# Modulated block with gated recurrence, latent attention and output projection

A Trainium2 kernel in Tile, and a series of changes to it. Each change is traced through the code, then its result is given.

The kernel reduces the conditioning vector `c` against rows of `ada` on the Vector engine (for column 16 on the Tensor engine) into shift, scale and gate columns of `mod`, then modulates the sixteen row blocks of `x` and projects them with float32r matmuls split into high and low parts, apart from 24 early F32 projections of block 0. Blocks are taken in the four `CHUNKS`, and partial projections stay in the `slot` tiles between chunks. The modulated blocks below `KZ` = 4 carry a factor `ib`, the root of the mean square, and their sums are multiplied by `rb`, its reciprocal, when chunk 2 begins. The recurrent branch, the latent attention and the gated output projection follow. Instructions on the sync queue keep program order, while the rest is ordered by reads and writes of tiles, by the slots of each tag and by `issue_after` edges.

## The inputs

The reference program's inputs, by name, type and shape:

~~~text
x: float32 [1, 512, 2048]
c: float32 [1, 2048]
positions: int32 [1, 512]
w_ada: float32 [1, 2048, 6144]
b_ada: float32 [1, 6144]
w_in: float32 [1, 2048, 4160]
conv_w: float32 [1, 4, 1024]
conv_b: float32 [1, 1024]
w_rg_a: float32 [1, 16, 64, 64]
b_rg_a: float32 [1, 1024]
w_rg_x: float32 [1, 16, 64, 64]
b_rg_x: float32 [1, 1024]
lru_lambda: float32 [1, 1024]
q_a_norm: float32 [1, 512]
w_uq: float32 [1, 512, 1536]
kv_a_norm: float32 [1, 512]
w_ukv: float32 [1, 512, 2048]
q_norm_nope: float32 [1, 128]
q_norm_rope: float32 [1, 64]
k_norm_nope: float32 [1, 128]
k_norm_rope: float32 [1, 64]
w_out: float32 [1, 2048, 2048]
~~~

## The kernel

This version passes the check below. Parts that the changes do not touch are left out, as marked.

~~~python
import itertools
import math
from contextlib import ExitStack, nullcontext
import numpy as np
import concourse.bass as bass
import concourse.bacc as bacc
import concourse.tile as tile
from concourse import mybir
from concourse.bass_utils import run_bass_kernel_spmd
F32 = mybir.dt.float32
F32R = mybir.dt.float32r
BF16 = mybir.dt.bfloat16
I32 = mybir.dt.int32
AF = mybir.ActivationFunctionType
ALU = mybir.AluOpType
AX = mybir.AxisListType
P = 128
S = 512
D = 2048
NK = D // P
NT = S // P
CHUNKS = ((0, 2), (2, 2), (4, 5), (9, 7))
KRS = ((0, 4), (4, 5), (9, 7))
EPS = 1e-6
MLA_H = 8
WIDE = (3, 2, 2)
NARROW = (6, 3, 3)
NPRE = 1
NPOST = 2
NU = 24
NS = 8
NRB = 8
GROUP = (4, 2, 1, 1)
RSTEPS = {1: 4, 2: 5, 3: 6, 4: 12, 5: 14, 6: 14, 7: 15, 8: 15}
MORDER = tuple(range(8)) + tuple(range(20, 24)) + tuple(range(16, 20)) + tuple(range(8, 16)) + tuple(range(24, 32))
TK = (7, 10, 10, 10, 10)
GSTART = 20
XSTEPS = (36, 40)
P0 = 8
SETUP = (2, 6)
WARM = (6, 0)
SQ_V = (1, 3, 5, 7)
EV_V = (2, 5, 8, 17)
NACC = 6
GRATE = 1.1
BANKS = dict(u=(0, 1, 3), f=(2,), sc=(4, 5), tp=(6,), op=(6,), tq=(7,), oa=(2, 3, 0, 1, 7, 4, 5, 6))
QUOTA = (13, 6, 5, 6, 10)
MAGIC = 12582912.0
C_BADA, C_CW, C_CB, C_BA, C_BX, C_LAM, C_QA, C_KVA, NVEC = 0, 48, 80, 88, 96, 104, 112, 116, 120
R_QN, R_KN, R_QR, R_KR, R_IF, R_ID, R_MK, NROW = 0, 128, 256, 320, 384, 416, 544, 672
TWO_PI = 2.0 * math.pi
def _cut(v, q):
    return round(v / q) * q
# ... lines 54 to 56 left out
def _mod2pi(v):
    return v - round(v / TWO_PI) * TWO_PI
C20, C8 = _mod2pi(2.0 ** 20), _mod2pi(256.0)
C20H, C8H = _cut(C20, 2.0 ** -9), _cut(C8, 2.0 ** -9)
INV_FREQ = np.array([
# ... lines 62 to 70 left out
def body(ctx, nc, tc, a):
    V, G, A, PE, DMA = nc.vector, nc.gpsimd, nc.scalar, nc.tensor, nc.sync
    last_tab = [None]
    def act(out, in_, func, **kw):
        return A.activation(out=out, in_=in_, func=func, **kw)
    def tab(out, in_, func, **kw):
        if last_tab[0] is None:
            i = act(out, in_, func, **kw)
        else:
            with tc.issue_after(last_tab[0]):
                i = act(out, in_, func, **kw)
        last_tab[0] = i.ins if hasattr(i, "ins") else i
        return i
    def stt(out, in0, scalar, in1, op0, op1, **kw):
        return V.scalar_tensor_tensor(out=out, in0=in0, scalar=scalar, in1=in1, op0=op0, op1=op1, **kw)
    mark = [None]
    def behind():
        return tc.issue_after(mark[0]) if mark[0] is not None else nullcontext()
    def ins_of(i):
        return i.ins if hasattr(i, "ins") else i
    def ts(o, i, s1, s2, o0, o1=None):
        if s2 is None:
            return V.tensor_scalar(out=o, in0=i, scalar1=s1, scalar2=None, op0=o0)
        return V.tensor_scalar(out=o, in0=i, scalar1=s1, scalar2=s2, op0=o0, op1=o1)
    def tt(o, x, y, op):
        return V.tensor_tensor(out=o, in0=x, in1=y, op=op)
    def split(hi, lo, src):
        act(hi, src, AF.Copy)
        return tt(lo, src, hi.bitcast(F32), ALU.subtract)
    def mm(out, lhsT, rhs, start, stop, **kw):
        return PE.matmul(out=out, lhsT=lhsT, rhs=rhs, start=start, stop=stop, **kw)
    def mm3(out, wh, wl, xh, xl, start, stop, **kw):
        mm(out, wh, xh, start, False, **kw)
        mm(out, wh, xl, False, False, **kw)
        mm(out, wl, xh, False, stop, **kw)
    def cols(i):
        return slice(i * P, (i + 1) * P)
    def mm_hi(out, wh, c0, xs, start, **kw):
        for i, (xh, xl) in enumerate(xs):
            mm(out, wh[:, cols(c0 + i)], xh, start and i == 0, False, **kw)
            mm(out, wh[:, cols(c0 + i)], xl, False, False, **kw)
    def mm_lo(out, wl, c0, xs, stop, **kw):
        for i, (xh, _) in enumerate(xs):
            last = mm(out, wl[:, cols(c0 + i)], xh, False, stop and i == len(xs) - 1, **kw)
        return last
    def mm3s(out, wh, wl, xs, start, stop):
        mm_hi(out, wh, 0, xs, start)
        mm_lo(out, wl, 0, xs, stop)
    def run(gen):
        for _ in gen:
            pass
    ctx.enter_context(tc.manual_schedule(engines={mybir.EngineType.SP}))
    cst = ctx.enter_context(tc.tile_pool(name="cst", bufs=1))
    pj = ctx.enter_context(tc.tile_pool(name="pj", bufs=1))
    big = ctx.enter_context(tc.tile_pool(name="big", bufs=1))
    psp = ctx.enter_context(tc.tile_pool(name="psp", bufs=1, space=bass.MemoryType.PSUM))
    wctx = ExitStack()
    WT = ("wraw", "whi", "wlo")
    wpool = [[wctx.enter_context(tc.tile_pool(name=t, bufs=1)) for t in WT], 2 * S, WIDE]
    p1ctx = ExitStack()
    p1 = p1ctx.enter_context(tc.tile_pool(name="p1", bufs=1))
    cyc = {}
    def banks(**kinds):
        for kind, lst in kinds.items():
            cyc[kind] = itertools.cycle(lst)
    def bank(kind, name):
        return psp.tile([P, S], F32, tag=f"b{next(cyc[kind])}", name=name)
    banks(mm=(0, 1, 2, 3, 4, 5), aux=(6, 7))
    def pjt(n, dt=F32, name=None):
        return pj.tile([P, S], dt, tag=f"pj{n}", name=name or f"pj{n}")
    def bigt(n, name, dt=F32):
        return big.tile([P, 2, S], dt, tag=f"B{n}", name=name)
    raws = itertools.cycle((None, None, None, 16, 17))
    def wtile(tag, name, dt=F32R):
        pools, n, bufs = wpool
        i = WT.index(tag)
        return pools[i].tile([P, n], dt, tag=tag, name=name, bufs=bufs[i])
    def wraw():
        n = next(raws) if wpool[1] > S and extra_raw[0] else None
        return wtile("wraw", "wraw", F32) if n is None else bigt(n, "wraw").rearrange("p k s -> p (k s)")
    extra_raw = [True]
    wlast = [None]
    def wload(src, n, after=None):
        raw = wraw()
        DMA.dma_start(out=raw[:, :n], in_=src)
        hi, lo = wtile("whi", "whi"), wtile("wlo", "wlo")
        act(hi[:, :n], raw[:, :n], AF.Copy)
        with tc.issue_after(after) if after is not None else nullcontext():
            wlast[0] = ins_of(tt(lo[:, :n], raw[:, :n], hi[:, :n].bitcast(F32), ALU.subtract))
        return hi, lo
    NB = 18
    vec = cst.tile([P, NVEC], F32, name="vec")
    row = cst.tile([P, NROW], F32, name="row")
    pos_i = cst.tile([P, NT], I32, name="pos_i")
    ident = row[:, R_ID:R_ID + P]
    ones = cst.tile([P, P], F32, name="ones")
    mhalf = cst.tile([P, 8], F32, name="mhalf")
    mod = cst.tile([P, 48], F32, name="mod")
    modh = cst.tile([P, 48], F32, name="modh")
    rl = cst.tile([P, 2, 2, NT], F32, name="rl")
    qtab = cst.tile([P, 2, NT, 64], F32, name="qtab")
    ktab = pjt(33, F32, "ktab").rearrange("p (f i c) -> p f i c", f=2, i=NT)
    sp8 = cst.tile([P, 8], F32, name="sp8")
    nsp8 = cst.tile([P, 8], F32, name="nsp8")
    kst_h = cst.tile([P, S], F32R, name="kst_h")
    kst_l = cst.tile([P, S], F32R, name="kst_l")
    ccol = p1.tile([P, NK], F32, name="ccol")
    A.dma_start(out=ccol, in_=a["ccol"])
    c4i = bigt(6, "c4i").rearrange("p k s -> p (k s)")[0:4, :S + 4]
    A.dma_start(out=c4i, in_=a["c4i"])
    c4, id4 = c4i[:, :S], c4i[:, S:]
    V.memset(ones, 1.0)
    V.memset(mhalf, -0.5)
    def rsq(out, ss, scale, n):
        G.tensor_scalar(out=out, in0=ss, scalar1=scale, scalar2=EPS, op0=ALU.mult, op1=ALU.add)
        G.tensor_tensor(out=out, in0=out, in1=mhalf[:, :n], op=ALU.pow)
    cb = p1.tile([P, 4, S], F32, name="cb")
    ch, cl = (pjt(9 + i, F32R, f"c4{n}")[0:4] for i, n in enumerate("hl"))
    sel = pjt(11, F32R, "sel")[0:4].rearrange("p (q o) -> p q o", q=4)
    junk = p1.tile([P, S], BF16, name="junk")
    V.memset(junk, 1.0)
    banks(cps=(0, 1, 2, 3), mr=(4, 5), un=(6, 4, 5, 0, 1, 2, 3), aux=(7,))
    junk_ps = bank("aux", "junk_ps")
    pe_last = [None]
    def chain(f):
        with tc.issue_after(pe_last[0]) if pe_last[0] is not None else nullcontext():
            i = f()
        pe_last[0] = ins_of(i)
        return i
    def warm(n):
        for _ in range(n):
            chain(lambda: mm(junk_ps, junk[:, :P], junk, True, True))
    xt = {}
    xn = [0]
    def xslot(name):
        n = xn[0]
        xn[0] += 1
        return pjt((36, 37, 34, 35)[n % 4], F32, name)
    def xload(k, keep=False):
        xt[k] = pjt(34 + k, F32, f"x{k}") if keep else xslot(f"x{k}")
        DMA.dma_start(out=xt[k], in_=a["x"][k])
    ttr_last = [None]
    def ttr(t, cv, j, first, last):
        with behind():
            ttr_last[0] = V.tensor_tensor_reduce(
                out=t, in0=t, in1=cv, op0=ALU.mult, op1=ALU.add, scale=1.0,
                scalar=vec[:, C_BADA + j:C_BADA + j + 1] if first else modh[:, j:j + 1],
                accum_out=(mod if last else modh)[:, j:j + 1])
    def ada(j, parts=(4,)):
        t = p1.tile([P, 4, S], F32, tag="ada", name="ada", bufs=3)
        n0 = 0
        for w in parts:
            c = slice(n0, n0 + w)
            DMA.dma_start(out=t[:, c], in_=a["ada"][j][:, n0 * S:(n0 + w) * S].rearrange("p (k s) -> p k s", k=w))
            ttr(t[:, c], cb[:, c], j, n0 == 0, n0 + w == 4)
            n0 += w
            yield
    def setup_rope():
        t2 = bigt(NK - 1, "rt")
        rt = [t2[:, i] for i in range(2)]
        tmp = lambda nm: rt["abcde".index(nm) // 4][:, cols("abcde".index(nm) % 4)]
        posf = cst.tile([P, NT], F32, name="posf")
        V.tensor_copy(out=posf, in_=pos_i)
        ang, nn, n2, xx, kk = tmp("a"), tmp("b"), tmp("c"), tmp("d"), tmp("e")
        for i in range(NT):
            ts(ang[:, i * 32:(i + 1) * 32], row[:, R_IF:R_IF + 32], posf[:, i:i + 1], None, ALU.mult)
        def rnd(o, i, s):
            ts(o, i, s, MAGIC, ALU.mult, ALU.add)
            ts(o, o, -MAGIC, None, ALU.add)
        def fma(o, i, s, o2):
            stt(o, i, s, o2, ALU.mult, ALU.add)
        rnd(nn, ang, 1.0 / 256.0)
        fma(ang, nn, -256.0, ang)
        rnd(n2, nn, 1.0 / 4096.0)
        fma(nn, n2, -4096.0, nn)
        ts(xx, n2, C20H, None, ALU.mult)
        fma(xx, nn, C8H, xx)
        rnd(kk, xx, 1.0 / TWO_PI)
        for c in (P1C, P2C, P3C):
            fma(xx, kk, -c, xx)
        fma(xx, n2, C20 - C20H, xx)
        fma(xx, nn, C8 - C8H, xx)
        rnd(kk, ang, 1.0 / TWO_PI)
        for c in (P1C, P2C, P3C):
            fma(ang, kk, -c, ang)
        tt(xx, xx, ang, ALU.add)
        rnd(kk, xx, 1.0 / TWO_PI)
        for c in (P1C, P2C, P3C):
            fma(xx, kk, -c, xx)
        ts(xx, xx, 3.1415925, -3.1415925, ALU.min, ALU.max)
        sn, cs = nn, n2
        tab(sn, xx, AF.Sin)
        tab(cs, xx, AF.Sin, scale=0.5)
        tt(cs, cs, cs, ALU.mult)
        ts(cs, cs, -2.0, 1.0, ALU.mult, ALU.add)
        sm = (128 + 64) ** -0.5
        ts(row[:, R_QN:R_QN + P], row[:, R_QN:R_QN + P], sm, None, ALU.mult)
        ts(row[:, R_QR:R_QR + 64], row[:, R_QR:R_QR + 64], sm, None, ALU.mult)
        for t, g0 in ((qtab, R_QR), (ktab, R_KR)):
            for f, sc in enumerate((cs, sn)):
                for hf in range(2):
                    gv = row[:, g0 + 32 * hf:g0 + 32 * hf + 32].rearrange("p (o c) -> p o c", o=1)
                    tt(t[:, f, :, 32 * hf:32 * hf + 32], sc.rearrange("p (i c) -> p i c", i=NT),
                       gv.broadcast_to([P, NT, 32]), ALU.mult)
    def setup_sp():
        lam = vec[:, C_LAM:C_LAM + 8]
        tmp = lambda nm: cst.tile([P, 8], F32, name="sp" + nm)
        ab, s, y, y2, acc, rc = (tmp(x) for x in "abcdef")
        ts(rc, lam, -1.0, None, ALU.mult)
        tt(ab, lam, rc, ALU.max)
        tab(s, ab, AF.Sigmoid, scale=-1.0)
        ts(rc, s, -1.0, 2.0, ALU.mult, ALU.add)
        V.reciprocal(out=rc, in_=rc)
        tt(y, s, rc, ALU.mult)
        tt(y2, y, y, ALU.mult)
        V.memset(acc, 1.0 / 17.0)
        for kx in range(7, -1, -1):
            tt(acc, acc, y2, ALU.mult)
            ts(acc, acc, 1.0 / (2 * kx + 1), None, ALU.add)
        tt(acc, acc, y, ALU.mult)
        ts(rc, lam, -1.0, 0.0, ALU.mult, ALU.max)
        ts(rc, rc, 8.0, None, ALU.mult)
        stt(sp8, acc, 16.0, rc, ALU.mult, ALU.add)
        ts(nsp8, sp8, -1.0, None, ALU.mult)
    ss8 = p1.tile([P, 8], F32, name="ss8")
    sqj, sqv = (bigt(n, "sqj").rearrange("p k s -> p (k s)") for n in (15, 14))
    def xsq(n):
        i, j = n // 2, n % 2
        t = bigt((2, 3, 8, 9, 10, 11, 12, 13)[n], "xtok").rearrange("p k s -> p (k s)")
        DMA.dma_start(out=t, in_=a["xtok"][i][:, j * 1024:(j + 1) * 1024])
        s = ss8[:, j * 4 + i:j * 4 + i + 1]
        if n in SQ_V:
            with behind():
                V.tensor_tensor_reduce(out=sqv, in0=t, in1=t, op0=ALU.mult, op1=ALU.add, scale=1.0, scalar=0.0,
                                       accum_out=s)
        else:
            act(sqj, t, AF.Square, accum_out=s)
    hh, hl = {}, {}
    KT0 = CHUNKS[0][1]
    XR, GR, QC, KVC, GA, KR = 0, 8, 16, 20, 24, 32
    wu = [pjt(24 + i, F32, "wu") for i in range(NU // 4)]
    def wu_load(n):
        DMA.dma_start(out=wu[n], in_=a["winu"][n])
    m0 = [bigt(4 + q, "m0").rearrange("p k s -> p (k s)").rearrange("p (b f) -> p b f", b=8) for q in range(2)]
    for q in range(4):
        DMA.dma_start(out=m0[q // 2][:, 4 * (q % 2):4 * (q % 2) + 4], in_=a["ada0"][:, 4 * q:4 * q + 4])
    xt[0] = pjt(30, F32, "x0")
    DMA.dma_start(out=xt[0], in_=a["x"][0])
    wu_load(0)
    DMA.dma_start(out=vec, in_=a["vec"])
    wu_load(1)
    A.dma_start(out=ident, in_=a["row"][:, R_ID:R_ID + P])
    tab(ccol, ccol, AF.Silu)
    V.tensor_copy(out=sel, in_=id4.rearrange("p (q o) -> p q o", o=1).broadcast_to([4, 4, P]))
    tab(c4, c4, AF.Silu)
    V.tensor_copy(out=ch, in_=c4)
    tt(cl, c4, ch.bitcast(F32), ALU.subtract)
    tab(p1.tile([P, 1], F32, name="sqrt0"), ones[:, 0:1], AF.Sqrt)
    warm(WARM[0])
    mr_ps, m0_ps = bank("mr", "mr_ps"), bank("mr", "m0_ps")
    for b in range(NK):
        if b and b % 4 == 0:
            warm(WARM[1])
        chain(lambda: mm(mr_ps[0:1, 0:P], ccol[:, b:b + 1], m0[b // 8][:, b % 8], b == 0, b == NK - 1))
    mrow = pjt(12, F32, "mrow")[0:1, 0:P]
    V.tensor_copy(out=mrow, in_=mr_ps[0:1, 0:P])
    chain(lambda: mm(m0_ps[:, 0:1], mrow, ones[0:1, 0:1], True, True))
    ts(vec[:, 16:32], vec[:, 16:32], 1.0, None, ALU.add)
    tt(mod[:, 16:17], m0_ps[:, 0:1], vec[:, 16:17], ALU.add)
    xs0 = pjt(31, F32, "xs0")
    mark[0] = ins_of(ts(xs0, xt[0], mod[:, 16:17], None, ALU.mult))
    cps = [bank("cps", "cb_ps") for _ in range(4)]
    def spread(r):
        for q in range(4):
            chain(lambda: mm(cps[q], sel[:, q], r, r is ch, r is cl))
    def proj_raw(n):
        ps = bank("un", "pu")
        chain(lambda: mm(ps, wu[n // 4][:, cols(n % 4)], xs0, True, True))
        with behind():
            if n in EV_V:
                V.tensor_copy(out=slot[MORDER[n]], in_=ps)
            else:
                act(slot[MORDER[n]], ps, AF.Copy)
    slot = {m: pjt(m) for m in MORDER[:NU]}
    spread(ch)
    for n in range(NU - NRB):
        if n % 2 == 0 and n < 14:
            xsq(n // 2)
        if n in (2, 6, 10, 13):
            wu_load({2: 2, 6: 3, 10: 4, 13: 5}[n])
        proj_raw(n)
        if not n:
            spread(cl)
            with behind():
                for q in range(4):
                    if q % 2:
                        V.tensor_copy(out=cb[:, q], in_=cps[q])
                    else:
                        act(cb[:, q], cps[q], AF.Copy)
        if n == 13:
            xsq(7)
    shift0 = ada(0, (3, 1))
    vx, yx, tx, rx = (p1.tile([P, NT], F32, name=n) for n in ("vx", "yx", "tx", "rx"))
    tt(vx, ss8[:, 0:4], ss8[:, 4:8], ALU.add)
    ts(vx, vx, 1.0 / D, EPS, ALU.mult, ALU.add)
    V.reciprocal(out=tx, in_=vx)
    tab(yx, tx, AF.Sqrt)
    tt(tx, yx, yx, ALU.mult)
    stt(tx, tx, -0.5, vx, ALU.mult, ALU.mult)
    stt(rx, tx, 1.5, yx, ALU.add, ALU.mult)
    ix = p1.tile([P, NT], F32, name="ix")
    mark[0] = ins_of(tt(ix, vx, rx, ALU.mult))
    def spread_col(ps, col):
        for i in range(NT):
            chain(lambda: mm(ps[:, cols(i)], col[:, i:i + 1].broadcast_to([P, P]), ident, True, True))
    ib_ps = bank("aux", "ib_ps")
    spread_col(ib_ps, ix)
    run(shift0)
    ib = bigt(7, "ib")[:, 0]
    rb = p1.tile([P, S], F32, name="rb")
    for n in range(NU - NRB, NU):
        proj_raw(n)
    act(ib, ib_ps, AF.Copy)
    KZ = sum(CHUNKS[1])
    def make_h(k):
        if 0 < k < KT0:
            yield from ada(16 + k, (2, 2))
            yield from ada(k, (2, 2))
        x, sc, sh = xt[k], mod[:, 16 + k:17 + k], mod[:, k:k + 1]
        t = bigt(k, f"h{k}", F32R)
        hh[k], hl[k] = t[:, 0], t[:, 1]
        if k < KZ:
            if k:
                act(x, x, AF.Copy, scale=sc)
                stt(x, ib, sh, x, ALU.mult, ALU.add)
            else:
                stt(x, ib_ps, sh, xs0, ALU.mult, ALU.add)
            act(hh[k], x, AF.Copy)
            i = tt(hl[k], x, hh[k].bitcast(F32), ALU.subtract)
            if k < KT0:
                mark[0] = wlast[0] = ins_of(i)
        else:
            stt(x, x, sc, rb, ALU.mult, ALU.mult)
            act(hh[k], x, AF.Identity, bias=sh)
            stt(hl[k], x, sh, hh[k].bitcast(F32), ALU.add, ALU.subtract)
        yield
    rows = [f + k for k in range(KT0, NK) for f in (16, 0)]
    tiles, loaded, summed = [], [0], [0]
    def row_load():
        j = rows[loaded[0]]
        if j >= 16:
            xload(j - 16)
        tiles.append(p1.tile([P, 4, S], F32, tag="ada", name="ada", bufs=3))
        DMA.dma_start(out=tiles[-1], in_=a["ada"][j].rearrange("p (k s) -> p k s", k=4))
        loaded[0] += 1
    def row_sums(n, tie=None):
        while summed[0] < n:
            row_load()
            mark[0] = wlast[0] if tie is None else tie
            j = rows[summed[0]]
            ttr(tiles.pop(0), cb, j, True, True)
            summed[0] += 1
            if j < 16:
                run(make_h(j))
    NCH = len(CHUNKS)
    slot.update({m: pjt(m) for m in range(33) if m not in slot})
    def evac(ci, m, ps):
        if ci == 0:
            act(slot[m], ps, AF.Copy)
        else:
            tt(slot[m], ps, slot[m], ALU.add)
    def hs(ci):
        k0, kc = CHUNKS[ci]
        return [(hh[k], hl[k]) for k in range(k0, k0 + kc)]
    def kept(ci, m, p):
        if ci == 2:
            tt(p, slot[m], rb, ALU.mult)
        elif ci:
            act(p, slot[m], AF.Copy)
    def store(ci, m, p):
        n = MORDER.index(m)
        if ci == 2 and n < NU:
            act(slot[m], p, AF.Identity, bias=b0[:, n:n + 1])
        else:
            act(slot[m], p, AF.Copy)
    def proj_group(ci, ms, src, ks):
        kc = len(ks)
        xs = [(hh[k], hl[k]) for k in ks]
        ps = [bank("mm", "pp") for _ in ms]
        for m, p in zip(ms, ps):
            kept(ci, m, p)
        kw = dict(skip_group_check=ci > 0)
        wh, wl = wload(src, len(ms) * kc * P)
        for i, p in enumerate(ps):
            mm_hi(p, wh, i * kc, xs, not ci, **kw)
        for i, m in enumerate(ms):
            mm_lo(ps[i], wl, i * kc, xs, True, **kw)
            store(ci, m, ps[i])
    def proj_stream(ci, ms, src, ks, ahead):
# ... lines 470 to 474 left out
        for j, k in enumerate(ks):
# ... lines 476 to 479 left out
            for n in range(len(ms) // 4):
                wh, wl = wload(src[j, n], 4 * P, None if k else mark[0])
                q = range(4 * n, 4 * n + 4)
                for i in q:
                    with tc.issue_after(tail[0]) if end and tail[0] is not None else nullcontext():
                        mm_hi(ps[i], wh, i % 4, x, not ci and j == 0, **kw)
                    if end:
                        tail[0] = ins_of(mm_lo(ps[i], wl, i % 4, x, True, **kw))
                        store(ci, ms[i], ps[i])
                if not end:
                    for i in q:
                        mm_lo(ps[i], wl, i % 4, x, False, **kw)
            if ci:
                ahead(k, tie)
    def proj_last(n, kind, parts):
        ps = bank(kind, "pp")
        kc = CHUNKS[LC][1]
        for k0, k1 in parts:
            wh, wl = wload(a[f"win{LC}"][n, :, k0 * P:k1 * P], (k1 - k0) * P)
            mm3s(ps, wh, wl, hs(LC)[k0:k1], k0 == 0, k1 == kc)
            if k1 == kc:
                evac(LC, MORDER[n], ps)
            yield
    def proj_kr(ci):
        k0, kc = KRS[ci]
        xs = [(hh[k], hl[k]) for k in range(k0, k0 + kc)]
        ps = bank("mm", "pk")
        raw = wraw()
        DMA.dma_start(out=raw[:, :kc * 64], in_=a[f"wkr{ci}"])
        hl_ = wtile("whi", "wkhl")
        w3 = hl_[:, :kc * P].rearrange("p (k h c) -> p k h c", k=kc, h=2)
        r3 = raw[:, :kc * 64].rearrange("p (k c) -> p k c", k=kc)
        act(w3[:, :, 0], r3, AF.Copy)
        tt(w3[:, :, 1], r3, w3[:, :, 0].bitcast(F32), ALU.subtract)
        if ci == 1:
            tt(slot[KR], slot[KR], rb, ALU.mult)
        for i, (h, l) in enumerate(xs):
            mm(ps, hl_[:, cols(i)], h, i == 0, False)
            mm(ps, hl_[:, cols(i)], l, False, i == kc - 1)
        evac(ci, KR, ps)
    NCH = len(CHUNKS)
    LC = NCH - 1
    def first_ahead(k):
        if k:
            xload(k)
            run(make_h(k))
    run(make_h(0))
    rb_ps, sh_ps = bank("un", "rb_ps"), bank("un", "sh_ps")
    spread_col(rb_ps, rx)
    act(rb, rb_ps, AF.Copy)
    chain(lambda: mm(sh_ps[:, 0:P], mod[:, 0:1].broadcast_to([P, P]), ident, True, True))
    shrow = p1.tile([P, P], F32, name="shrow")
    act(shrow, sh_ps[:, 0:P], AF.Copy)
    banks(mm=(0, 1, 2, 3, 4, 5, 6, 7))
    proj_stream(0, MORDER[NU:NU + NS], a["wins0"], (0, 1), first_ahead)
    row_sums(1)
    b0 = p1.tile([P, NU], F32, name="b0")
    row_sums(2)
    def bias0():
        for n0 in range(0, NU, 8):
            n1 = min(NU, n0 + 8)
            t = bigt(13 + n0 // 8, "w0t").rearrange("p k s -> p (k s)")
            DMA.dma_start(out=t[:, :(n1 - n0) * P], in_=a["w0t"][:, n0 * P:n1 * P])
            with behind():
                for n in range(n0, n1):
                    c = cols(n - n0)
                    V.tensor_tensor_reduce(out=t[:, c], in0=t[:, c], in1=shrow, op0=ALU.mult, op1=ALU.add,
                                           scale=1.0, scalar=0.0, accum_out=b0[:, n:n + 1])
            yield
    def ahead(k, tie):
        row_sums(RSTEPS[k], tie)
        if k >= 5:
            next(bias, None)
    bias = bias0()
    ks = tuple(range(1, sum(CHUNKS[1])))
    proj_stream(1, MORDER[:NS], a["wins1"], ks, ahead)
    steps = [(MORDER[NS + 2 * g:NS + 2 * g + 2], a["win1a"][g], ks) for g in range((NU - NS) // 2)]
    steps += [(MORDER[NU + 2 * g:NU + 2 * g + 2], a["win1"][g], ks[1:]) for g in range((32 - NU) // 2)]
    n0, n1 = summed[0], 12
    for g, st in enumerate(steps):
        proj_group(1, *st)
        row_sums(n0 + (n1 - n0) * (g + 1) // len(steps))
        if g == len(steps) // 2:
            proj_kr(0)
    DMA.dma_start(out=row[:, :R_ID], in_=a["row"][:, :R_ID])
    DMA.dma_start(out=row[:, R_MK:], in_=a["row"][:, R_MK:])
    DMA.dma_start(out=pos_i, in_=a["pos"])
    ks = tuple(range(CHUNKS[2][0], sum(CHUNKS[2])))
    proj_stream(2, MORDER[:NS], a["wins2"], ks, ahead)
    n0, n1 = summed[0], 2 * (NK - KT0)
    for g in range(32 - NS):
        if g == 12:
            proj_kr(1)
        if g == SETUP[0]:
            with tc.issue_after(wlast[0]):
                setup_sp()
        if g == SETUP[1]:
            with tc.issue_after(wlast[0]):
                setup_rope()
        proj_group(2, MORDER[NS + g:NS + g + 1], a["win2"][g], ks)
        if g < 31 - NS:
            row_sums(n0 + (n1 - n0) * (g + 1) // (31 - NS))
    p1ctx.close()
    extra_raw[0] = False
    rgctx = ExitStack()
    rg = rgctx.enter_context(tc.tile_pool(name="rg", bufs=1))
    LK0 = CHUNKS[-1][0]
    FREE = list(range(LK0)) + list(range(16, NB))
    kvt = [bigt(FREE[i], f"kvt{i}", F32R) for i in range(5)]
    XC = [FREE[5 + i] for i in range(4)]
    AL = [FREE[9 + i] for i in range(2)]
    xcn, aln = [0], [0]
    def half(tags, cnt, cache, name):
        n = cnt[0]
        cnt[0] += 1
        if n % 2 == 0:
            cache[0] = bigt(tags[(n // 2) % len(tags)], name)
        return cache[0][:, n % 2]
    xcc, alc = [None], [None]
    def tmp(name):
        return rg.tile([P, S], F32, tag="t", name=name, bufs=4)
    def rg_conv(m):
# ... lines 602 to 607 left out
        xs = rg.tile([P, 2, S], F32R, tag="xs", name="xs", bufs=2)
        xh, xl = xs[:, 0], xs[:, 1]
        split(xh, xl, xc)
        raw = rg.tile([P, 256], F32, tag="graw", name="graw", bufs=2)
        DMA.dma_start(out=raw, in_=a["wrg"][m])
        gh = rg.tile([P, 256], F32R, tag="gh", name="gh", bufs=2)
        gl = rg.tile([P, 256], F32R, tag="gl", name="gl", bufs=2)
# ... lines 615 to 624 left out
    def rg_decay(m):
        r = slot[XR + m]
        al = half(AL, aln, alc, "al")
        tab(al, r, AF.Exp, scale=nsp8[:, m:m + 1])
        tab(r, r, AF.Tanh, scale=sp8[:, m:m + 1])
        a2 = tmp("a2")
        act(a2, al, AF.Square)
        stt(r, a2, 1.0, r, ALU.add, ALU.mult)
        return al
    def rg_scan(m, xc, al):
        r = slot[XR + m]
        tt(xc, r, xc, ALU.mult)
        V.tensor_tensor_scan(out=r, data0=al, data1=xc, initial=0.0, op0=ALU.mult, op1=ALU.add)
    def lat_stat(sq0, j, src):
        if j == 0:
            act(sq0, src, AF.Square)
            return
        sq = tmp("lsq")
        act(sq, src, AF.Square)
        tt(sq0, sq0, sq, ALU.add)
        if j == 3:
            ps = bank("aux", "lps")
            for i in range(NT):
                mm(ps[:, i:i + 1], sq0[:, i * P:(i + 1) * P], ones[:, 0:1], True, True)
            return ps
    def lat_fin(ps, which):
        ss = cst.tile([P, NT], F32, name=f"ls{which}")
        V.tensor_copy(out=ss, in_=ps[:, 0:NT])
        rsq(rl[:, which, 0, :], ss, 1.0 / 512.0, NT)
        tt(rl[:, which, 1, :], rl[:, which, 0, :], rl[:, which, 0, :], ALU.mult)
    def lat_split(hi, lo, src, gcol):
        act(hi, src, AF.Copy, scale=vec[:, gcol:gcol + 1])
        stt(lo, src, vec[:, gcol:gcol + 1], hi.bitcast(F32), ALU.mult, ALU.subtract)
# ... lines 658 to 662 left out
    def latent(m, base, which, hi, lo, gcol, cache=[None]):
        j = m - base
        if j == 0:
            cache[0] = rg.tile([P, S], F32, tag="lacc", name="lacc")
        lps = lat_stat(cache[0], j, slot[m])
        if j:
            hi[j] = pjt(m - 1, F32R, f"lat{m}")
        lat_split(hi[j], lo[j], slot[m], gcol + j)
        if j == 3:
            lat_fin(lps, which)
    def do_kr():
# ... lines 674 to 684 left out
        sk = cst.tile([P, NT], F32, name="sk")
# ... lines 686 to 689 left out
        A_ = ab[:, 0:256].rearrange("p (i c) -> p i c", i=NT)
        B_ = ab[:, 256:512].rearrange("p (i c) -> p i c", i=NT)
# ... lines 692 to 704 left out
    def fin_gr(m):
        yt = tmp("yt")
        tt(yt, slot[XR + m], slot[GR + m], ALU.mult)
        yh[m] = pjt(XR + m, F32R, f"yh{m}")
        yl[m] = pjt(GR + m, F32R, f"yl{m}")
        split(yh[m], yl[m], yt)
# ... lines 711 to 749 left out
    wpool[:] = [[ctx.enter_context(tc.tile_pool(name=t + "n", bufs=1)) for t in WT], S, NARROW]
    p3ctx = ExitStack()
    p3 = p3ctx.enter_context(tc.tile_pool(name="p3", bufs=1))
    mask = p3.tile([P, S], F32, name="mask")
    V.memset(mask[:, :S - P], 0.0)
    act(mask[:, S - P:], row[:, R_MK:], AF.Copy)
    HT = FREE[5:]
    banks(**BANKS)
    KT, QT = HT[0:3], HT[3:6]
    grp = {}
    def produce(g):
# ... lines 761 to 763 left out
        qp = [p3.tile([P, S], F32R, tag=f"qp{(2 * g + d) % 3}", name="qp") for d in range(2)]
# ... lines 765 to 796 left out
        def nope(pb, u, which, grow, dst):
            kt = p3.tile([P, S], F32, tag="kt", name="kt", bufs=2)
            s = p3.tile([P, 4], F32, tag="hs", name="hs", bufs=2)
            for i in range(2):
                act(kt[:, i * 256:(i + 1) * 256], pb[i][:, 0:256], AF.Copy)
            for q in range(4):
                jk = p3.tile([P, P], BF16, tag="jk", name="jk")
# ... lines 804 to 823 left out
        def val(pb, u):
            for i in range(2):
                for d in range(2):
                    c0 = 256 + d * P
                    act(vt4[d][:, 2 * u + i], pb[i][:, c0:c0 + P], AF.Copy, scale=rl[:, 0, 0, 2 * u + i:2 * u + i + 1])
            yield
        def qrope(pb, u):
            if u == 0:
                qs.append(p3.tile([P, S], F32, tag="qs", name="qs"))
            for i in range(2):
                act(qs[0][:, cols(2 * u + i)], pb[i][:, 256:384], AF.Copy)
            yield
        qs = []
        def qpe():
            o = p3.tile([P, S], F32, tag="qb", name="qo")
            act(o, qs[0], AF.Square)
            s = p3.tile([P, 8], F32, tag="hs8", name="hs8")
# ... lines 841 to 849 left out
            B_ = p3.tile([P, S], F32, tag="qa", name="qB")
# ... lines 851 to 861 left out
            H = (slice(0, 64), slice(64, P))
# ... lines 863 to 866 left out
        def qfin(pb, u):
            fs = [qrope(pb, u), nope(pb, u, 1, R_QN, qT)]
            return fs + [qpe()] if u else fs
        yield from unit("wq", 384, qh, ql, qfin)
        yield from unit("wkv", 512, kvh, kvl, lambda pb, u: [nope(pb, u, 0, R_KN, kT), val(pb, u)])
    def attend(g):
        kT, qT, qp, vt4 = grp[g]
        for hd in range(2):
            h = 2 * g + hd
            PT = p3.tile([P, NT, S], F32, tag="PT", name="PT")
            def block(i):
# ... lines 878 to 885 left out
                nm = p3.tile([P, 1], F32, tag="nm", name="nm", bufs=4)
                sm = p3.tile([P, 1], F32, tag="sm", name="sm", bufs=4)
                V.tensor_tensor_reduce(out=sp[:, :n], in0=sp[:, :n], in1=mask[:, S - n:], op0=ALU.add, op1=ALU.min,
                                       scale=-1.0, scalar=3e38, accum_out=nm)
                pr = p3.tile([P, S], F32, tag="pr", name="pr", bufs=2)
# ... lines 891 to 900 left out
            def pv():
# ... lines 902 to 905 left out
                yt = p3.tile([P, S], F32, tag="yt", name="yt")
# ... lines 907 to 922 left out
    YS = [QC + 3, KVC + 3, KR, 33, 34, KVC, KVC + 1, KVC + 2]
    ops = {}
    HV = [slice(0, S // 2), slice(S // 2, S)]
# ... lines 926 to 944 left out
    AT = list(range(LK0, 16))
    def load_c():
        for i in range(2):
            t = bigt(AT[5 + i], f"cbo{i}")
            DMA.dma_start(out=t, in_=a["c"][2 * i:2 * i + 2].rearrange("(o k) s -> o k s", o=1).broadcast_to([P, 2, S]))
            cb2.append(t)
# ... lines 951 to 953 left out
    ring.append(lambda: p3.tile([P, 2, S], F32, tag="ada3", name="ada"))
    gq, loaded, gated = [], [0], [0]
    def gload():
        j, hf = 32 + order[loaded[0] // 2], loaded[0] % 2
        t = ring[loaded[0] % len(ring)]()
        A.dma_start(out=t, in_=a["ada"][j][:, hf * 1024:(hf + 1) * 1024].rearrange("p (k s) -> p k s", k=2))
        gq.append(t)
        loaded[0] += 1
    def gate():
        j, hf = 32 + order[gated[0] // 2], gated[0] % 2
        ttr(gq.pop(0), cb2[hf], j, hf == 0, hf == 1)
        gated[0] += 1
    def gates(n):
        ready, freed = len(gq), gated[0]
        while loaded[0] < min(32, freed + len(ring)):
            gload()
        while ready and gated[0] < n:
            with tc.issue_after(wlast[0]):
                gate()
            ready -= 1
    XRT = FREE[0:5] + [KT[0], KT[1], QT[0]]
    xo, nload = {}, [0]
    def oload():
        n = nload[0]
        mp = order[2 * n] // 2
        nload[0] += 1
        xo[mp] = bigt(XRT[n], "xo")
        for d in range(2):
            DMA.dma_start(out=xo[mp][:, d], in_=a["x"][2 * mp + d])
    def paced():
        st = 0
        for n, _ in enumerate(fillers()):
            if n >= GSTART:
                gates(int(st * GRATE))
                st += 1
            if n in XSTEPS:
                oload()
            yield
# ... lines 992 to 1035 left out
    def advance():
        for g_ in list(pipe):
            try:
                next(g_)
            except StopIteration:
                pipe.remove(g_)
# ... lines 1042 to 1070 left out
    def ofin(m, ps):
        r = xo[m // 2][:, m % 2]
        for i, t in enumerate(HV if m == order[-1] else [slice(0, S)]):
            stt(r[:, t], (ps if m != order[-1] else ops[m, i])[:, t], mod[:, 32 + m:33 + m], r[:, t], ALU.mult, ALU.add)
            A.dma_start(out=a["out"][m][:, t], in_=r[:, t])
# ... lines 1076 to 1079 left out
    for n, m in enumerate(order):
        if n < 4:
            mm3(ops[m], wh[:, cols(n)], wl[:, cols(n)], yh[15], yl[15], False, True)
        ks = [] if n < 4 else [(15, 16)] if m in half3 else [(12, 16)] if m in half else [(8, 12), (12, 16)]
        if m not in acc and m not in half:
            ks = [(0, 4), (4, 8)] + ks
        while gated[0] < 2 * n + 2:
            gates(32)
        for k0, k1 in ks:
            gates(min(32, gated[0] + 1))
            oproj(m, k0, k1, k0 == 0 or (m in acc and k0 == 8), k1 == 16)
        if nload[0] < min(8, n // 2 + 2):
            oload()
# ... lines 1093 to 1098 left out
def _layout(x, c, positions, w_ada, b_ada, w_in, conv_w, conv_b, w_rg_a, b_rg_a, w_rg_x, b_rg_x, lru_lambda,
# ... lines 1100 to 1102 left out
    d = {}
    d["x"] = con(x[0].T).reshape(NK, P, S)
    d["xtok"] = con(x[0]).reshape(NT, P, D)
    d["c"] = con(c).reshape(4, S)
    d["c4i"] = np.concatenate([d["c"], np.eye(4, dtype=f)], axis=1)
    d["ccol"] = con(c.reshape(NK, P).T)
    d["ada0"] = con(w_ada[0].reshape(NK, P, 3, D)[:, :, 1, :P].transpose(1, 0, 2))
    d["pos"] = con(positions[0].reshape(NT, P).T)
    d["ada"] = con(w_ada[0].T).reshape(48, P, D)
    w = w_in[0]
    cols = np.concatenate([w[:, 0:2048], w[:, 2048:2560], w[:, 2560:3072], w[:, 3136:4160]], axis=1)
    c4 = cols.reshape(NK, P, 32, P)
    c4 = c4[:, :, list(MORDER)]
    def groups(k0, k1, n0, n1, G):
        t = c4[k0:k1, :, n0:n1].reshape(k1 - k0, P, (n1 - n0) // G, G, P)
        return con(t.transpose(2, 1, 3, 0, 4)).reshape((n1 - n0) // G, P, G * (k1 - k0) * P)
    def pieces(k0, k1, n0, n1):
        return con(c4[k0:k1, :, n0:n1].reshape(k1 - k0, P, (n1 - n0) // 4, 4 * P).transpose(0, 2, 1, 3))
    d["winu"] = pieces(0, 1, 0, NU)[0]
    d["w0t"] = con(c4[0, :, :NU].transpose(2, 1, 0)).reshape(P, NU * P)
    d["wins0"] = pieces(0, 2, NU, NU + NS)
    kn = sum(CHUNKS[1])
    d["wins1"] = pieces(1, kn, 0, NS)
    d["win1a"] = groups(1, kn, NS, NU, 2)
    d["win1"] = groups(2, kn, NU, 32, 2)
    k0, k1 = CHUNKS[2][0], sum(CHUNKS[2])
    d["wins2"] = pieces(k0, k1, 0, NS)
    d["win2"] = groups(k0, k1, NS, 32, 1)
    d["win3"] = groups(CHUNKS[3][0], NK, 0, 32, 1)
    kr4 = w[:, 3072:3136].reshape(NK, P, 64)
    for ci, (k0, kc) in enumerate(KRS):
        d[f"wkr{ci}"] = con(kr4[k0:k0 + kc].transpose(1, 0, 2)).reshape(P, kc * 64)
    g = np.zeros((8, P, 2, P), f)
    for m in range(8):
        for gi, wr in enumerate((w_rg_a[0], w_rg_x[0])):
            for b in range(2):
                g[m, b * 64:(b + 1) * 64, gi, b * 64:(b + 1) * 64] = wr[2 * m + b]
    d["wrg"] = g.reshape(8, P, 256)
    kv = w_ukv[0].reshape(4, P, 4, 2, 2, P)
    d["wkv"] = con(kv.transpose(2, 1, 0, 4, 3, 5)).reshape(4, P, 2048)
    uq = w_uq[0].reshape(4, P, 4, 2, 192).transpose(2, 1, 0, 3, 4)
    parts = [uq[..., 0:128].reshape(4, P, 4, 256), uq[..., 128:192].reshape(4, P, 4, 128)]
    d["wq"] = con(np.concatenate(parts, axis=-1)).reshape(4, P, 1536)
    d["wlast"] = con(w_out[0][15 * P:, NACC * P:(NACC + 4) * P])
    d["wout"] = con(w_out[0].reshape(16, P, 16, P).transpose(2, 1, 0, 3)).reshape(16, P, 2048)
    v = np.zeros((P, NVEC), f)
    v[:, 0:48] = b_ada[0].reshape(48, P).T
    v[:, C_CW:C_CW + 32] = conv_w[0].reshape(4, 8, P).transpose(2, 0, 1).reshape(P, 32)
    for col, arr in ((C_CB, conv_b), (C_BA, b_rg_a), (C_BX, b_rg_x), (C_LAM, lru_lambda)):
        v[:, col:col + 8] = arr[0].reshape(8, P).T
    for col, arr in ((C_QA, q_a_norm), (C_KVA, kv_a_norm)):
        v[:, col:col + 4] = arr[0].reshape(4, P).T
    d["vec"] = v
    r = np.zeros((P, NROW), f)
    for col, arr in ((R_QN, q_norm_nope), (R_KN, k_norm_nope), (R_QR, q_norm_rope), (R_KR, k_norm_rope)):
        r[:, col:col + arr.shape[1]] = arr[0][None, :]
    r[:, R_IF:R_IF + 32] = INV_FREQ[None, :]
    r[:, R_ID:R_ID + P] = np.eye(P, dtype=f)
    r[:, R_MK:R_MK + P] = np.triu(np.full((P, P), -1e30, f), 1)
    d["row"] = r
    return d
def kernel(**inputs):
    arrays = _layout(**{k: np.asarray(v) for k, v in inputs.items()})
    nc = bacc.Bacc("TRN2", target_bir_lowering=False, num_devices=1, dynamic_dma_scratch_size=1024)
    a = {k: nc.dram_tensor("in_" + k, v.shape, mybir.dt.from_np(v.dtype), kind="ExternalInput").ap()
         for k, v in arrays.items()}
    a["out"] = nc.dram_tensor("out", (16, P, S), F32, kind="ExternalOutput").ap()
    with tile.TileContext(nc, schedule_with_timeline_sim=True) as tc:
        with ExitStack() as ctx:
            body(ctx, nc, tc, a)
    r = run_bass_kernel_spmd(nc, [{"in_" + k: v for k, v in arrays.items()}], core_ids=[0])
    o = np.asarray(r.results[0]["out"]).reshape(D, S)
    return np.ascontiguousarray(o.T).reshape(1, S, D)
~~~

## The check

Each version is built for the chip and then run in the instruction-level simulator with its race detector on. The run must end, and the outputs must be finite and agree with the reference within bounds. A version can fail by a data race (a PSUM bank conflict among them), a semaphore race, a deadlock, NaN or inf, wrong values, a read of memory that it has not written, or a refusal by the build. The simulator fills memory that was never written with NaN and refuses most reads of bytes that still belong to an earlier tile. Tile gives a tile its slot at its first write; tiles of one tag take their slots in the order in which the code first writes them, while other ready work may be reordered; a deadlock over slots is found when the kernel is built.

## Change 1, to the kernel above

This one passes the check and is taken as given; a later change starts from it.

~~~diff
--- before.py
+++ after.py
@@ -28,8 +28,10 @@
 NPRE = 1
 NPOST = 2
 NU = 24
+NF = 8
+PLAN = {0: "cqq", 1: "sq", 2: "wq", 4: "q", 6: "q", 8: "wq", 10: "q"}
 NS = 8
-NRB = 8
+NRB = 6
 GROUP = (4, 2, 1, 1)
 RSTEPS = {1: 4, 2: 5, 3: 6, 4: 12, 5: 14, 6: 14, 7: 15, 8: 15}
 MORDER = tuple(range(8)) + tuple(range(20, 24)) + tuple(range(16, 20)) + tuple(range(8, 16)) + tuple(range(24, 32))
@@ -38,7 +40,7 @@
 XSTEPS = (36, 40)
 P0 = 8
 SETUP = (2, 6)
-WARM = (6, 0)
+WARM = (8, 2)
 SQ_V = (1, 3, 5, 7)
 EV_V = (2, 5, 8, 17)
 NACC = 6
@@ -178,6 +180,7 @@
     A.dma_start(out=ccol, in_=a["ccol"])
     c4i = bigt(6, "c4i").rearrange("p k s -> p (k s)")[0:4, :S + 4]
     A.dma_start(out=c4i, in_=a["c4i"])
+    A.dma_start(out=vec, in_=a["vec"])
     c4, id4 = c4i[:, :S], c4i[:, S:]
     V.memset(ones, 1.0)
     V.memset(mhalf, -0.5)
@@ -308,67 +311,83 @@
     hh, hl = {}, {}
     KT0 = CHUNKS[0][1]
     XR, GR, QC, KVC, GA, KR = 0, 8, 16, 20, 24, 32
-    wu = [pjt(24 + i, F32, "wu") for i in range(NU // 4)]
+    wu = [pjt(24 + i, F32, "wu") for i in range(NF // 4)]
     def wu_load(n):
         DMA.dma_start(out=wu[n], in_=a["winu"][n])
-    m0 = [bigt(4 + q, "m0").rearrange("p k s -> p (k s)").rearrange("p (b f) -> p b f", b=8) for q in range(2)]
-    for q in range(4):
-        DMA.dma_start(out=m0[q // 2][:, 4 * (q % 2):4 * (q % 2) + 4], in_=a["ada0"][:, 4 * q:4 * q + 4])
+    m0 = p1.tile([P, 4, S], F32, tag="ada", name="m0", bufs=3).rearrange("p k s -> p (k s)")
+    m0 = m0.rearrange("p (b f) -> p b f", b=NK)
+    for q in range(2):
+        DMA.dma_start(out=m0[:, 8 * q:8 * q + 8], in_=a["ada0"][:, 8 * q:8 * q + 8])
     xt[0] = pjt(30, F32, "x0")
     DMA.dma_start(out=xt[0], in_=a["x"][0])
-    wu_load(0)
-    DMA.dma_start(out=vec, in_=a["vec"])
-    wu_load(1)
-    A.dma_start(out=ident, in_=a["row"][:, R_ID:R_ID + P])
+    for n in range(NF // 4):
+        wu_load(n)
     tab(ccol, ccol, AF.Silu)
     V.tensor_copy(out=sel, in_=id4.rearrange("p (q o) -> p q o", o=1).broadcast_to([4, 4, P]))
     tab(c4, c4, AF.Silu)
     V.tensor_copy(out=ch, in_=c4)
     tt(cl, c4, ch.bitcast(F32), ALU.subtract)
     tab(p1.tile([P, 1], F32, name="sqrt0"), ones[:, 0:1], AF.Sqrt)
+    ts(vec[:, 16:32], vec[:, 16:32], 1.0, None, ALU.add)
+    x0b = pjt(28, F32, "x0b")
+    act(x0b, xt[0], AF.Copy, scale=vec[:, 16:17])
     warm(WARM[0])
     mr_ps, m0_ps = bank("mr", "mr_ps"), bank("mr", "m0_ps")
+    cps = [bank("cps", "cb_ps") for _ in range(4)]
+    def spread(r, qs=range(4)):
+        for q in qs:
+            chain(lambda: mm(cps[q], sel[:, q], r, r is ch, r is cl))
     for b in range(NK):
-        if b and b % 4 == 0:
-            warm(WARM[1])
-        chain(lambda: mm(mr_ps[0:1, 0:P], ccol[:, b:b + 1], m0[b // 8][:, b % 8], b == 0, b == NK - 1))
+        if b == NK // 2:
+            spread(ch)
+        chain(lambda: mm(mr_ps[0:1, 0:P], ccol[:, b:b + 1], m0[:, b], b == 0, b == NK - 1))
     mrow = pjt(12, F32, "mrow")[0:1, 0:P]
     V.tensor_copy(out=mrow, in_=mr_ps[0:1, 0:P])
+    spread(cl, range(2))
     chain(lambda: mm(m0_ps[:, 0:1], mrow, ones[0:1, 0:1], True, True))
-    ts(vec[:, 16:32], vec[:, 16:32], 1.0, None, ALU.add)
-    tt(mod[:, 16:17], m0_ps[:, 0:1], vec[:, 16:17], ALU.add)
+    spread(cl, range(2, 4))
+    warm(WARM[1])
     xs0 = pjt(31, F32, "xs0")
-    mark[0] = ins_of(ts(xs0, xt[0], mod[:, 16:17], None, ALU.mult))
-    cps = [bank("cps", "cb_ps") for _ in range(4)]
-    def spread(r):
-        for q in range(4):
-            chain(lambda: mm(cps[q], sel[:, q], r, r is ch, r is cl))
+    mark[0] = ins_of(stt(xs0, xt[0], m0_ps[:, 0:1], x0b, ALU.mult, ALU.add))
+    xs0h, xs0l = pjt(26, F32R, "xs0h"), pjt(27, F32R, "xs0l")
+    slot = {m: pjt(m) for m in MORDER[:NU]}
+    wuw = []
+    def wuw_load(n):
+        wuw.append(wload(a["winv"][n], 8 * P))
     def proj_raw(n):
         ps = bank("un", "pu")
-        chain(lambda: mm(ps, wu[n // 4][:, cols(n % 4)], xs0, True, True))
+        if n < NF:
+            chain(lambda: mm(ps, wu[n // 4][:, cols(n % 4)], xs0, True, True))
+        else:
+            wh, wl = wuw[(n - NF) // 8]
+            c = cols((n - NF) % 8)
+            chain(lambda: mm(ps, wh[:, c], xs0h, True, False))
+            chain(lambda: mm(ps, wh[:, c], xs0l, False, False))
+            chain(lambda: mm(ps, wl[:, c], xs0h, False, True))
         with behind():
             if n in EV_V:
                 V.tensor_copy(out=slot[MORDER[n]], in_=ps)
             else:
                 act(slot[MORDER[n]], ps, AF.Copy)
-    slot = {m: pjt(m) for m in MORDER[:NU]}
-    spread(ch)
+    xsteps = iter(range(8))
     for n in range(NU - NRB):
-        if n % 2 == 0 and n < 14:
-            xsq(n // 2)
-        if n in (2, 6, 10, 13):
-            wu_load({2: 2, 6: 3, 10: 4, 13: 5}[n])
+        for what in PLAN.get(n, ()):
+            if what == "q":
+                xsq(next(xsteps))
+            elif what == "w":
+                wuw_load(len(wuw))
+            elif what == "c":
+                with behind():
+                    for q in range(4):
+                        if q % 2:
+                            V.tensor_copy(out=cb[:, q], in_=cps[q])
+                        else:
+                            act(cb[:, q], cps[q], AF.Copy)
+            else:
+                with behind():
+                    split(xs0h, xs0l, xs0)
         proj_raw(n)
-        if not n:
-            spread(cl)
-            with behind():
-                for q in range(4):
-                    if q % 2:
-                        V.tensor_copy(out=cb[:, q], in_=cps[q])
-                    else:
-                        act(cb[:, q], cps[q], AF.Copy)
-        if n == 13:
-            xsq(7)
+    DMA.dma_start(out=ident, in_=a["row"][:, R_ID:R_ID + P])
     shift0 = ada(0, (3, 1))
     vx, yx, tx, rx = (p1.tile([P, NT], F32, name=n) for n in ("vx", "yx", "tx", "rx"))
     tt(vx, ss8[:, 0:4], ss8[:, 4:8], ALU.add)
@@ -535,6 +554,8 @@
     row_sums(1)
     b0 = p1.tile([P, NU], F32, name="b0")
     row_sums(2)
+    with behind():
+        V.reciprocal(out=rb, in_=ib)
     def bias0():
         for n0 in range(0, NU, 8):
             n1 = min(NU, n0 + 8)
@@ -1118,7 +1139,8 @@
         return con(t.transpose(2, 1, 3, 0, 4)).reshape((n1 - n0) // G, P, G * (k1 - k0) * P)
     def pieces(k0, k1, n0, n1):
         return con(c4[k0:k1, :, n0:n1].reshape(k1 - k0, P, (n1 - n0) // 4, 4 * P).transpose(0, 2, 1, 3))
-    d["winu"] = pieces(0, 1, 0, NU)[0]
+    d["winu"] = pieces(0, 1, 0, NF)[0]
+    d["winv"] = pieces(0, 1, NF, NU)[0].reshape(2, -1, P, 4 * P).transpose(0, 2, 1, 3).reshape(2, P, -1)
     d["w0t"] = con(c4[0, :, :NU].transpose(2, 1, 0)).reshape(P, NU * P)
     d["wins0"] = pieces(0, 2, NU, NU + NS)
     kn = sum(CHUNKS[1])
~~~

## Change 2, on top of change 1

~~~diff
--- before.py
+++ after.py
@@ -543,9 +543,7 @@
             xload(k)
             run(make_h(k))
     run(make_h(0))
-    rb_ps, sh_ps = bank("un", "rb_ps"), bank("un", "sh_ps")
-    spread_col(rb_ps, rx)
-    act(rb, rb_ps, AF.Copy)
+    sh_ps = bank("un", "sh_ps")
     chain(lambda: mm(sh_ps[:, 0:P], mod[:, 0:1].broadcast_to([P, P]), ident, True, True))
     shrow = p1.tile([P, P], F32, name="shrow")
     act(shrow, sh_ps[:, 0:P], AF.Copy)
@@ -578,6 +576,9 @@
     steps += [(MORDER[NU + 2 * g:NU + 2 * g + 2], a["win1"][g], ks[1:]) for g in range((32 - NU) // 2)]
     n0, n1 = summed[0], 12
     for g, st in enumerate(steps):
+        if g == 1:
+            with tc.issue_after(wlast[0]):
+                V.reciprocal(out=rb, in_=ib)
         proj_group(1, *st)
         row_sums(n0 + (n1 - n0) * (g + 1) // len(steps))
         if g == len(steps) // 2:
~~~

The change removes `rb_ps` with its spread and its copy into `rb`, and adds a `V.reciprocal` of `ib` into `rb` at `g == 1` of the `steps` loop. Two things are to be checked: whether `rb` is written before `make_h(4)` first reads it, and whether `ib` still holds its slot of tag `B7` when each reciprocal reads it.

Two lines now write `rb`: `V.reciprocal(out=rb, in_=ib)` after `row_sums(2)`, and the same instruction at `g == 1`. `rows` starts 18, 2, 19, 3, 20, 4, so `make_h(4)` runs with the sixth row sum. `RSTEPS[3]` = 6 places that in `ahead(3)` of `proj_stream(1, ...)`, which the code calls after the first reciprocal. `make_h(2)` and `make_h(3)` take the branch `k < KZ` and read `ib`, not `rb`. `rb` is written in full before its first reader, and since `ix` is `vx` times `rx`, its reciprocal is, up to rounding, the value that `rb_ps` carried.

`ib` is `bigt(7, "ib")[:, 0]`, filled by `act(ib, ib_ps, AF.Copy)`. The next tile of `B7` is first written by `make_h(7)`, at the twelfth row sum. `steps` has 8 + 4 = 12 entries and starts with six sums done, so `row_sums(n0 + (n1 - n0) * (g + 1) // len(steps))` reaches 12 only at g = 11. Both reciprocals stand earlier, and the new tile waits for every access of the old one. `ib` keeps its slot for both reads.

Verdict: it passes the check.

Result: the version passed the check.

## Change 3, on top of change 2

~~~diff
--- before.py
+++ after.py
@@ -576,9 +576,6 @@
     steps += [(MORDER[NU + 2 * g:NU + 2 * g + 2], a["win1"][g], ks[1:]) for g in range((32 - NU) // 2)]
     n0, n1 = summed[0], 12
     for g, st in enumerate(steps):
-        if g == 1:
-            with tc.issue_after(wlast[0]):
-                V.reciprocal(out=rb, in_=ib)
         proj_group(1, *st)
         row_sums(n0 + (n1 - n0) * (g + 1) // len(steps))
         if g == len(steps) // 2:
~~~

The change removes the `V.reciprocal` of `ib` into `rb` that is issued at `g == 1` of the `steps` loop. Two things are to be checked: whether another write of `rb` comes before its first reader, `make_h(4)`, and whether `rb` still holds the reciprocal of `ib` when `kept` and `proj_kr` multiply by it.

With the instruction at `g == 1` gone, one `V.reciprocal(out=rb, in_=ib)` remains, issued after `row_sums(2)`. That call sums row 2, after row 18 in `row_sums(1)`, and ends in `make_h(2)`, which takes the branch `k < KZ` with `KZ` = 4 and reads `ib`. `make_h(3)` comes with the fourth sum and takes the same branch. `make_h(4)` comes with the sixth, since `rows` runs 18, 2, 19, 3, 20, 4, and `RSTEPS[3]` = 6 places it in `ahead(3)`. The remaining write precedes that read in code order, and the dependency on `rb` orders the two.

`rb` is `p1.tile([P, S], F32, name="rb")`, the only tile of its tag, and `p1ctx.close()` stands after the last group of chunk 2. Both `tt(p, slot[m], rb, ALU.mult)` and `tt(slot[KR], slot[KR], rb, ALU.mult)` only read it, as does `make_h` for k of 4 and above. `ib` is not rewritten between the two places where a reciprocal stood, so the removed instruction stored the same quotient again. `rb` holds the reciprocal at every multiplication.

Verdict: it passes the check.

Result: the version passed the check.

## Change 4, on top of change 2

~~~diff
--- before.py
+++ after.py
@@ -180,7 +180,6 @@
     A.dma_start(out=ccol, in_=a["ccol"])
     c4i = bigt(6, "c4i").rearrange("p k s -> p (k s)")[0:4, :S + 4]
     A.dma_start(out=c4i, in_=a["c4i"])
-    A.dma_start(out=vec, in_=a["vec"])
     c4, id4 = c4i[:, :S], c4i[:, S:]
     V.memset(ones, 1.0)
     V.memset(mhalf, -0.5)
@@ -576,9 +575,6 @@
     steps += [(MORDER[NU + 2 * g:NU + 2 * g + 2], a["win1"][g], ks[1:]) for g in range((32 - NU) // 2)]
     n0, n1 = summed[0], 12
     for g, st in enumerate(steps):
-        if g == 1:
-            with tc.issue_after(wlast[0]):
-                V.reciprocal(out=rb, in_=ib)
         proj_group(1, *st)
         row_sums(n0 + (n1 - n0) * (g + 1) // len(steps))
         if g == len(steps) // 2:
~~~

The change removes the `A.dma_start` into `vec` and the `V.reciprocal` into `rb` at `g == 1` of the `steps` loop. Two things are to be checked: whether `rb` is written before `make_h(4)` reads it, and whether `vec` is loaded before `ts(vec[:, 16:32], ...)` and the scale of `x0b` read it.

`rb` keeps one writer, `V.reciprocal(out=rb, in_=ib)` after `row_sums(2)`. `make_h(4)` is reached with the sixth row sum, in `ahead(3)`, since `rows` runs 18, 2, 19, 3, 20, 4 and `RSTEPS[3]` = 6. The write precedes that read, so this place holds.

`vec` is `cst.tile([P, NVEC], F32, name="vec")`, 120 columns without initial contents. In the version it starts from, one transfer fills it, `A.dma_start(out=vec, in_=a["vec"])`, and the diff deletes that line. The first instruction to touch the tile is then `ts(vec[:, 16:32], vec[:, 16:32], 1.0, None, ALU.add)`. It writes 16 columns, which gives the tile its slot, but its input is the same 16 columns on 128 partitions, and nothing has stored into them.

The scale of `x0b` reads `vec[:, 16:17]` from the result of that `ts`, and `shift0` needs `cb` first, so the `ts` meets the gap before they do. It reads uninitialised bytes of `vec`. The modulation biases in columns 0 to 47 are missing for the same reason.

Verdict: it reads memory that it has not written, or goes out of bounds.

Result: the version read memory that it had not written, or went out of bounds.

~~~text
RuntimeError: Attempt to read data for sbuf tensor vec_81 (id: 6) accessed memory that's uninitialized
~~~

## Change 5, on top of change 2

~~~diff
--- before.py
+++ after.py
@@ -40,7 +40,7 @@
 XSTEPS = (36, 40)
 P0 = 8
 SETUP = (2, 6)
-WARM = (8, 2)
+WARM = (6, 0)
 SQ_V = (1, 3, 5, 7)
 EV_V = (2, 5, 8, 17)
 NACC = 6
@@ -576,9 +576,6 @@
     steps += [(MORDER[NU + 2 * g:NU + 2 * g + 2], a["win1"][g], ks[1:]) for g in range((32 - NU) // 2)]
     n0, n1 = summed[0], 12
     for g, st in enumerate(steps):
-        if g == 1:
-            with tc.issue_after(wlast[0]):
-                V.reciprocal(out=rb, in_=ib)
         proj_group(1, *st)
         row_sums(n0 + (n1 - n0) * (g + 1) // len(steps))
         if g == len(steps) // 2:
~~~

The change sets `WARM` to `(6, 0)` and removes the `V.reciprocal` into `rb` at `g == 1` of the `steps` loop. Two things are to be checked: whether no result depends on the number of matmuls that `warm` writes to `junk_ps`, and whether `rb` holds the reciprocal of `ib` before `make_h(4)` reads it.

`warm(n)` issues n matmuls `mm(junk_ps, junk[:, :P], junk, True, True)`, so the new counts are six before `mr_ps` and none before `xs0`. `junk` is filled by `V.memset(junk, 1.0)`, and no printed line reads `junk_ps`. It sits in bank 7, the only `aux` bank; `ib_ps` takes that bank next, and each of its four matmuls starts its own 128 columns with `start` true. In `chain` a pass of zero matmuls leaves `pe_last[0]` on the last `spread` matmul, so the sequence continues. No result depends on the count.

`rb` has one write left, `V.reciprocal(out=rb, in_=ib)` after `row_sums(2)`, and `ib` was filled by `act(ib, ib_ps, AF.Copy)` long before it. Rows are summed as 18, 2, 19, 3, 20, 4, so `make_h(4)`, the first reader, runs with the sixth sum; `RSTEPS[2]` = 5 stops short of it and `RSTEPS[3]` = 6 reaches it inside `proj_stream(1, ...)`. The reciprocal stands ahead of that call, and the read waits for it. `rb` holds its value.

Verdict: it passes the check.

Result: the version passed the check.
